# A change to a kernel

A Trainium2 kernel in raw Bass. Each change is traced through the code before it is run; then its result is given, and at the end why.

## The inputs

From the reference program:

~~~python
D_MODEL = 1024
BATCH = 1
SEQ = 512
DEPTH = 2
GRID_W = 64
CTX_LEN = 256
N_MIXERS = 4
ROPE_BASE = 10000.0
NORM_EPS = 1e-6
NEG_INF = -1e30
Q_BLOCK = 128
NA_HEADS = 16
NA_HEAD_DIM = D_MODEL // NA_HEADS
NA_WIN_ROWS = 8
NA_WIN_COLS = 16
RW_HEAD = 64
RW_HEADS = D_MODEL // RW_HEAD
RW_DECAY_LORA = 64
RW_ICLR_LORA = 64
RW_GATE_LORA = 128
RW_GN_EPS = 64e-5
MLA_HEADS = 16
MLA_Q_RANK = 384
MLA_KV_RANK = 256
MLA_NOPE = 64
MLA_ROPE = 32
MLA_V = 64
SWA_Q_HEADS = 16
SWA_KV_HEADS = 4
SWA_GROUP = SWA_Q_HEADS // SWA_KV_HEADS
SWA_HEAD_DIM = 64
SWA_WINDOW = 128
N_EXPERTS = 16
EC_CAPACITY = 2
D_FF_EXPERT = 1024
N_BRANCHES = 4
BRANCH_WIDTH = 256
HEAD_DIM = 64
N_HEADS = BRANCH_WIDTH // HEAD_DIM
N_IDX_HEADS = 4
IDX_DIM = 32
TOPK_MAX = 256
CONV_WIDTH = 3
CHUNK = 128
N_GROUPS = 4
GROUP_DIM = BRANCH_WIDTH // N_GROUPS
PLE_DIM = 256
ROPE_THETA = 10000.0
EPS = 1e-6
IDX_W_SCALE = (N_IDX_HEADS * IDX_DIM) ** -0.5
IN_COLS = sum(IN_SPLITS)
_first_inputs = second_inputs
def setup_inputs(seed=0):
    out = dict(first_inputs(seed))
    for name, value in second_inputs(seed + 1).items():
        if name != "x":
            out[name + "_2"] = value
    return out
def setup_inputs(seed=0):
    import zlib
    import numpy as np
    out = dict(_drawn_inputs(seed))
    spreads = {}
    factors = {'na_q_g': 5.042, 'na_k_g': 4.19, 'rw_w1': 2.711, 'rw_w2': 2.807, 'rw_ln_b': 7.849}
    for name, (base, spread) in spreads.items():
        noise = np.random.default_rng([zlib.crc32(name.encode()), seed]).standard_normal(out[name].shape)
        drawn = base * np.exp(spread * noise) if base else spread * noise
        out[name] = jnp.asarray(drawn.astype(out[name].dtype))
    for name, factor in factors.items():
        out[name] = (out[name] * factor).astype(out[name].dtype)
    return out
~~~

## The kernel

This version passes the check below. Parts that the changes do not touch are left out, as marked.

~~~python
import itertools
from contextlib import ExitStack
import concourse.bass as bass
import numpy as np
from concourse import mybir
from concourse.alu_op_type import AluOpType as ALU
F32 = mybir.dt.float32
I32 = mybir.dt.int32
F32R = mybir.dt.float32r
ACT = mybir.ActivationFunctionType
AX = mybir.AxisListType.X
MUL, ADD, SUB, MAX = ALU.mult, ALU.add, ALU.subtract, ALU.max
D = 1024
# ... lines 14 to 30 left out
    def at(self, *event):
        return self.sem, (self.table[event] if self.counted else self.table.get(event, 0))
# ... lines 33 to 37 left out
    def wait_ge(self, sem, value):
        if self.e is not None and value > self.made.get(id(sem), 0):
            self.made[id(sem)] = value
            self.e.wait_ge(sem, value)
# ... lines 42 to 93 left out
        before, self.empty[b] = self.empty[b], emptied
# ... lines 95 to 104 left out
    def __init__(self, P, name, slots, rounded=None):
# ... lines 106 to 126 left out
    return plain, P.sb(shape, F32R, name=name + "r", ctx=ctx)
# ... lines 128 to 132 left out
        self.P, self.ring, self.name, self.w, self.pooled = P, ring, name, w, pool
# ... lines 134 to 153 left out
        return (self.P.pool if m in self.pooled else self.P.dve).at('low', m, *self.name)
# ... lines 155 to 226 left out
    P.ident = P.sb([128, 128], name="ident")
    P.mhalf = P.sb([128, 16], name="mhalf")
# ... lines 229 to 235 left out
def bc(row, parts=128):
    return row.partition_broadcast(parts)
# ... lines 238 to 250 left out
def pe_dense(P, e, stage, ring, loads, groups, lhs, emptied, nk=8, widths=None):
# ... lines 252 to 276 left out
    P.modT = P.sb([128, 2, 48, 2], name="modT")
    P.amod = P.sb([128, 2, 2, 8, 2], name="amod")
    P.arow, P.grow = [], []
def mod_products(P, ctx):
    P.pcol = P.sb([128, 128], name="pcol", ctx=ctx)
    P.cz = P.sb([128, 8, 32], name="cz", ctx=ctx)
def mod_rows(P, ctx, n=2):
    P.arow.append(P.sb([128, n, 128], name="arow", ctx=ctx))
def gate_rows(P, ctx):
    P.grow.append(P.sb([8, 2, 256], name="grow", ctx=ctx))
# ... lines 287 to 885 left out
def moe(P, I, l, mod, srcs, acc, cap, nr, name, before, order, stored):
# ... lines 887 to 889 left out
    with ExitStack() as c:
        raw = P.sb([128, nr, 2, 1024], name="raw", ctx=c)
        xinT = P.sb([128, 8, 16, 96 if two else 64], name="xinT", ctx=c)
        affT = P.sb([16, 2, nch * 128], name="affT", ctx=c) if two else acc[0:16, 4, :].rearrange("p (a t) -> p a t", a=2)
# ... lines 894 to 899 left out
        moe_route(P, I, l, srcs, acc, cap, name, before, order, stored, chunks, nch, H, late, xinT, affT[:, 0], affT[:, 1], pix, bcc, *slots)
        moe_experts(P, I, l, mod, srcs, acc, name, chunks, nch, H, late, xinT, affT[:, 0], affT[:, 1], pix, bcc, *slots)
class Quarters:
    def __init__(self, P, I, l, name, raw, woven):
        self.P, self.name, self.raw, self.nr = P, name, raw, raw.shape[1]
# ... lines 905 to 915 left out
def moe_route(P, I, l, xs, x, cap, name, before, order, stored, chunks, nch, H, late, xinT, affT, posn, pix, bcc, posr, wslot, idr):
# ... lines 917 to 951 left out
    def pe(e):
# ... lines 953 to 996 left out
        row = lambda m: pe_ada_turn(P, e, 16 + m)
        block(0)
        for m in range(3):
            block(m + 1)
            row(m)
        places(chunks[0])
        block(4)
        row(3)
# ... lines 1005 to 1007 left out
        for gi, (s, ch, e0, ne, cp) in enumerate(groups):
# ... lines 1009 to 1011 left out
            for k in range(8):
# ... lines 1013 to 1019 left out
                if gi == 0 and k in (1, 4, 7):
                    block(5 + k // 3)
                    row(4 + k // 3)
# ... lines 1023 to 1028 left out
            if gi == 0:
                row(7)
# ... lines 1031 to 1236 left out
def moe_experts(P, I, l, mod, srcs, acc, name, chunks, nch, H, late, xinT, affT, posn, pix, bcc, posr, wslot, idr):
    two = len(srcs) == 2
    d = ExitStack()
    hid = P.sb([128, 512], name="hid", ctx=d) if two else acc[:, 4, 0:512]
# ... lines 1241 to 1243 left out
        S = [P.sb([128, 2, 512], F32R, name="S", ctx=d) for _ in range(2)]
# ... lines 1245 to 1248 left out
        S = [sel[:, 1:3], hl[:, 1, 0].rearrange("p (n m) -> p n m", n=2)]
    Yw = P.sb([128, 512], name="Yw", ctx=d) if two else acc[:, 4, 512:1024]
    gl = P.sb([128, 2, 512], name="gl", ctx=d) if two else acc[:, 5, :].rearrange("p (e n) -> p e n", e=2)
# ... lines 1252 to 1267 left out
    def pe(e):
# ... lines 1269 to 1272 left out
        for what, *a in plan:
# ... lines 1274 to 1375 left out
            elif what == 'scatter':
# ... lines 1377 to 1386 left out
                for n in range(2):
                    b, free = P.banks.take(k_('scatter', g, i, n), (P.dve, name, 'acc', g, i, n))
                    for f in free:
                        e.wait_ge(*f)
                    if i < 4:
                        terms = [(pr, pt) for pr in sorted({pair(ex) for ex in GROUPS[g]}) for pt in range(2)]
                        for pr, pt in terms:
                            ins = e.matmul(P.psum[:, b, :], S[pr][:, n, i * 128:(i + 1) * 128], Y[pr][:, n, pt, :], (pr, pt) == terms[0], (pr, pt) == terms[-1])
# ... lines 1395 to 1452 left out
    def dve(e):
        fence(P, e, k_('route'))
        for what, *a in plan:
# ... lines 1456 to 1509 left out
            elif what == 'scatter':
# ... lines 1511 to 1515 left out
                for n in range(2):
                    e.wait_ge(*P.pe.at(name, 'scatter', g, i, n))
                    if g:
                        e.wait_ge(*P.dve.at(name, 'acc', g - 1, i, n))
                    e.tensor_tensor(acc[:, i, cols(n)], acc[:, i, cols(n)], P.bank(name, 'scatter', g, i, n), ADD).then_inc(*P.dve.inc(name, 'acc', g, i, n))
# ... lines 1521 to 1525 left out
    def sp(e):
# ... lines 1527 to 1536 left out
        for s, (src, ch) in enumerate(zip(srcs, chunks)):
            e.wait_ge(*P.pool.at(name, 'lowx', ch[-1]))
            e.dma_start(acc[:, ch[0]:ch[-1] + 1], src.rearrange("(c p) n -> p c n", p=128)).then_inc(*s_res[s].inc(name))
# ... lines 1540 to 1572 left out
def rwkv(P, I, mod, acc, accr, ready, xl, outs, ring, before):
    S = {n: P.dram([1024, 768], f"S{n}") for n in 'rkv'}
# ... lines 1575 to 1579 left out
    with ExitStack() as c:
# ... lines 1581 to 1585 left out
        with ExitStack() as h:
# ... lines 1587 to 1589 left out
            rw_norm(P, I, acc, ready, hT, xr, pv, stay, before)
            kk = acc[:].rearrange("p c n -> p (c n)").rearrange("p (k n) -> p k n", k=8)
            rw_project(P, I, acc, accr, ready, xl, ring, hT, hTr, xr, xrr, pv, stay, th, la, S, vd, gd, kk)
        rw_features(P, I, mod, ring, S, F, Tm, Ad, th, la, pv, Lm, bon, kk)
        V = P.sb([128, 6, D], name="V", ctx=c)
        sa = P.sb([128, 2, 32, 32], name="sa", ctx=c)
        sT = P.sb([128, 2, 32, 32], name="sT", ctx=c)
        R = Reader(P, I, acc, V, th, sa, sT, bon, gd, xl)
        loads = rw_scan(P, I, ring, F, Tm, Ad, Td, vd, Lm, th, la, acc, V, sa, sT, R)
        rw_readout(P, I, mod, outs, ring, acc, V, R, loads)
def rw_norm(P, I, acc, ready, hT, xr, pv, stay, before):
# ... lines 1601 to 1605 left out
    pr = P.sb([104, 128], name="rwpr", ctx=d)
# ... lines 1607 to 1614 left out
    def pe(e):
# ... lines 1616 to 1621 left out
        e.turn(P.psum[:, b, 0:104], pr[:], P.ident).then_inc(*P.pe.inc('rwpv'))
# ... lines 1623 to 1630 left out
    def act(e):
        fence(P, e, before)
        for c in range(6):
            e.wait_ge(*ready(c))
            e.wait_ge(*P.act.last())
            e.activation(junk, acc[:, c, :], ACT.Square, accum_out=ss[:, c:c + 1]).then_inc(*P.act.inc('rw', 'square', c))
# ... lines 1637 to 1647 left out
    def dve(e):
# ... lines 1649 to 1655 left out
        for c in range(6):
            e.wait_ge(*P.pool.at('rw', 'rs', c // 2))
            e.wait_ge(*ready(c))
            e.tensor_scalar(x[:, c, :], acc[:, c, :], rs[:, c:c + 1], None, MUL).then_inc(*P.dve.inc('rw', 'normed', c))
# ... lines 1660 to 1671 left out
    def sp(e):
        fence(P, e, before)
        for r, src in (((0, 48), I['rw_mix'][0].rearrange("s (k p) -> (s k) p", p=128)),
# ... lines 1675 to 1679 left out
            e.dma_start(pr[r[0]:r[1], :], src).then_inc(*s_pr.inc())
# ... lines 1681 to 1683 left out
def rw_project(P, I, acc, accr, ready, xl, ring, hT, hTr, xr, xrr, pv, stay, th, la, S, vd, gd, kk):
# ... lines 1685 to 1702 left out
    flat, flatr = (X[:].rearrange("p c n -> p (c n)").rearrange("p (i k t) -> p i k t", i=2, k=6) for X in (acc, accr))
# ... lines 1704 to 2010 left out
    def sp(e):
# ... lines 2012 to 2014 left out
        for c in range(4):
            e.wait_ge(*ready(c))
            e.dma_start(xl[c * 128:c * 128 + 128, :], acc[:, c, :]).then_inc(*s_xl.inc())
# ... lines 2018 to 2263 left out
READ = (('mean', 1), ('var', 1), ('mean', 2), ('var', 2), ('scale', 1), ('scale', 2), ('mix', 1), ('mix', 2), ('turn', 1), ('turn', 2))
class Reader:
    def __init__(self, P, I, y, V, th, sa, sT, bon, gd, xl):
        self.P, self.I, self.y, self.V, self.bon, self.gd, self.xl = P, I, y, V, bon, gd, xl
# ... lines 2268 to 2282 left out
    def act(self, e, what, c):
        P = self.P
        if what == 'mean':
            e.wait_ge(*P.dve.at('ycentred', c))
            e.wait_ge(*P.pool.at('row', 185))
# ... lines 2288 to 2290 left out
        if what == 'turn':
            e.wait_ge(*P.pe.at('rw_oT', c, 1))
            e.activation(self.V[:, c, 512:1024], P.bank('rw_oT', c, 1), ACT.Copy).then_inc(*P.act.inc('rw_oT', c, 1))
    def dve(self, e, what, c):
        P, y, hv, b16 = self.P, self.y[:, c, :], self.hv, self.b16
# ... lines 2296 to 2307 left out
        if what == 'scale':
# ... lines 2309 to 2312 left out
            for row, how in ((4, MUL), (5, ADD)):
                e.wait_ge(*P.dve.last())
                e.tensor_tensor(y, y, self.V[:, row, :], how).then_inc(*P.dve.inc('scaled', c) if row == 5 else P.dve.inc())
        if what == 'mix':
            e.wait_ge(*P.dve.at('scaled', c))
            e.wait_ge(*P.pool.at('bonus', c))
            e.tensor_tensor(y, y, self.V[:, c, :], ADD).then_inc(*P.dve.inc())
# ... lines 2320 to 2322 left out
        if what == 'turn':
            e.wait_ge(*P.pe.at('rw_oT', c, 0))
            e.tensor_copy(self.V[:, c, 0:512], P.bank('rw_oT', c, 0)).then_inc(*P.dve.inc('rw_oT', c, 0))
    def pool(self, e, what, c):
        P = self.P
        if what == 'mean':
            e.wait_ge(*P.sig("rwv_in").at('rw_scan'))
            e.tensor_tensor(self.hv(self.V[:, c, :]), self.hv(self.V[:, c, :]), self.b16(self.bon[:, c, :]), MUL).then_inc(*P.pool.inc('bonus', c))
# ... lines 2331 to 2335 left out
        P = self.P
# ... lines 2337 to 2340 left out
    def rows(self, e):
        P, I = self.P, self.I
        e.wait_ge(*P.pe.at('recur', 3))
        e.dma_start(self.V[:, 4, :], bc(I['rw_ln_g'][0])).then_inc(*self.s_lg.inc())
        e.dma_start(self.V[:, 5, :], bc(I['rw_ln_b'][0])).then_inc(*self.s_lg.inc('readout'))
        e.wait_ge(*P.pool.at('row', 185))
# ... lines 2347 to 2397 left out
            gram(r + 1, 2)
            blocks(r + 1)
        one(r)
        some(3 if r else 7)
        recur(r, 1, 'u')
        if more:
            gram(r + 1, 3)
        recur(r, 1, 's')
        recur(r, 1, 'y')
        some(3)
        one(r)
        if more:
            level(r + 1, 0)
            recur(r + 1, 0, 'x1')
            level(r + 1, 1)
        if r + 2 < 12:
            load_m(r + 2)
        if r in (2, 9):
            rows_in(r)
def rw_scan(P, I, ring, F, Tm, Ad, Td, vd, Lm, th, la, acc, V, sa, sT, R):
    d = ExitStack()
    y, dt_ = acc[:, 0:4], acc[:, 4].rearrange("p (z b n) -> p z b n", z=2, b=2)
    main = th[:, 128:640].rearrange("p (z n) -> p z n", z=2)
    own = th[:, 640:704].rearrange("p (b n) -> p b n", b=2)
    emm = P.sb([128, 2, 8, 12], name="emm", ctx=d)
    St = P.sb([128, 2, 8, 64], name="St", ctx=d)
    ar_ = P.sb([128, 3, 2, 4, 256], name="far", ctx=d)
    Z_ = P.sb([128, 2, 2, 8, 64], name="Z", ctx=d)
    Q = la[:, 512:768]
    X = la[:, 0:512]
    VU_ = P.sb([128, 2, 2, 2, 512], name="VU", ctx=d)
    spr = acc[:, 5, :]
    lent = [ring.load((P.pe, 'recur', 11)) for _ in range(3)]
    loads = [by_products(P, ring) for _ in range(2)]
    spare = [ring.whole(i).rearrange("p a b -> p (a b)") for i in lent]
    G_ = [P.sb([128, 2, 8, 256], name="GG", ctx=d)[:], spare[0].rearrange("p (z h n) -> p z h n", z=2, h=8)]
    bk_ = spare[1].rearrange("p (i z k t) -> p i z k t", i=2, z=2, k=4)
    tm_ = spare[2].rearrange("p (i z c n) -> p i z c n", i=2, z=2, c=2)
    s_c, s_v = P.sig("rwconst_in"), P.sig("rwv_in")
    s_f, s_t, s_d = [P.sig(f"f{i}_out") for i in range(3)], [P.sig(f"t{i}_out") for i in range(3)], [P.sig(f"dg{i}_out") for i in range(2)]
    square = lambda i: acc[:, i, :].rearrange("p (a b) -> p a b", a=32)
    A_of, T_of = (lambda n: sa[:, n % 2] if n else square(5)), (lambda n: sT[:, n % 2] if n else square(3))
    stored = [(s, 'all') for s in s_f + s_t + s_d] + [(P.sig(f"gate1{w}_out"), 'gate', 1, w) for w in range(2)]
    s_ar = [P.sig(f"ar{i}_in") for i in range(3)]
    s_bk = [P.sig(f"bk{i}_in") for i in range(2)]
    s_tm = [P.sig(f"tm{i}_in") for i in range(2)]
    s_sa = [P.sig(f"sa{i}_in") for i in range(6)]
    s_td = [P.sig(f"td{n}_out") for n in range(6)]
    s_vu = [P.sig(f"vu{i}_in") for i in range(2)]
    s_dt = P.sig("dt_in")
    step = lambda r: r // 2
    group = lambda r: r % 2
    chunk = lambda r, z: ORDER[z][step(r)]
    lat = lambda r: step(r) >= 2
    cut = lambda z, i: i if z == 0 else 1 - i
    half = lambda c: slice(64 * c, 64 * c + 64)
    ar = lambda r, z: ar_[:, r % 3, z]
    bk = lambda r, z: bk_[:, r % 2, z]
    tm = lambda r, z: tm_[:, r % 2, z]
    VU = lambda r, z: VU_[:, r % 2, z]
    pair = lambda c: slice(128 * c, 128 * c + 128)
    reads = lambda c: slice(192 * c, 192 * c + 64)
    keys = lambda c: slice(64 + 64 * c, 128 + 64 * c)
    bank_of = lambda z, k: slice(256 * z + 64 * k, 256 * z + 64 * k + 64)
    G = lambda r, z: G_[r % 2][:, z]
    Z = lambda r, z: Z_[:, r % 2, z]
    DT = lambda z: dt_[:, z, z]
    DZ = lambda z: dt_[:, z, 1 - z]
    walk = [[2 * n + cut(z, i) for n in ORDER[z] for i in range(2)] for z in range(2)]
    hd = lambda r, h: slice(group(r) * 512 + h * 64, group(r) * 512 + h * 64 + 64)
    sh = lambda h: slice(h * 64, h * 64 + 64)
    state = lambda r, z: St[:, z, 4 * group(r):4 * group(r) + 4, :]
    def couples(z):
        return [(b + 32 * z, b + 32 * (1 - z)) for b in (0, 64)]
    def row(u):
        n, i = divmod(u, 31)
        return n, i + 1, (n - 1 if i == 0 and n else None)
    def skip(*a):
        pass
    def solve_row(e, by, u):
# ... lines 2478 to 2484 stand in the diff
            e.wait_ge(*s_sa[n].at('sa', n))
            e.wait_ge(*P.pool.at('unit', n))
        e.wait_ge(*by.last())
        e.tensor_tensor(pr, a, b, MUL).then_inc(*by.inc())
        e.wait_ge(*by.last())
        e.tensor_tensor(Tv[:, i:32, 0:i], Tv[:, i:32, 0:i], pr, SUB).then_inc(*by.inc('row', u))
    def Tv_of(n):
        return T_of(n).rearrange("p a b -> p (a b)")
    def squares(e, n):
        for z in range(2):
            e.dma_start(A_of(n)[64 * z:64 * z + 64], Ad[z][:, ORDER[z][n], :].rearrange("(q i) s -> q i s", i=32)).then_inc(*s_sa[n].inc())
        s_sa[n].name('sa', n)
    def pe(e):
        def const():
            fence(P, e, 'rw_features', *stored)
        def gram(r, s):
            z, g = divmod(s, 2)
            e.wait_ge(*s_ar[r % 3].at('ar', r))
            e.wait_ge(*s_bk[r % 2].at('bk', r))
            banks = []
            for p in range(2):
                b, free = P.banks.take(('gram', r, s, p), (P.dve, 'gram', r, s, p))
                banks.append(b)
                for f in free:
                    e.wait_ge(*f)
            for i in range(2):
                for c in range(2):
                    cols = pair(c) if lat(r) else keys(c)
                    for p in range(2):
                        k = 2 * g + i
                        ins = e.matmul(P.psum[:, banks[p], i * 256 + cols.start:i * 256 + cols.stop], bk(r, z)[half(p), k, pair(c)], ar(r, z)[half(p), k, cols],
                                       (i, c) == (0, 0), True)
            ins.then_inc(*P.pe.inc('gram', r, s))
        def level(r, what):
            key = (('q5', 'z5')[what], r)
            b, free = P.banks.take(key, (P.act,) + key)
            if what == 0:
                e.wait_ge(*P.dve.at('gram', r, 3, 1))
                e.wait_ge(*P.dve.at('turned', r))
            else:
                e.wait_ge(*P.act.at('q5', r))
            for f in free:
                e.wait_ge(*f)
            for h in range(8):
                hs = slice(h * 32, h * 32 + 32)
                for lo, hi, z in [pair + (z,) for z in range(2) for pair in couples(z)]:
                    if what == 0:
                        c0 = (128 if hi < 64 else 64) + hi % 64
                        ins = e.matmul(P.psum[hi:hi + 32, b, hs], G(r, z)[lo:lo + 32, h, c0:c0 + 32], DT(z)[lo:lo + 32, hs], h == 0, True)
                    else:
                        ins = e.matmul(P.psum[lo:lo + 32, b, hs], Q[hi:hi + 32, hs], DZ(z)[hi:hi + 32, hs], h == 0, True)
            ins.then_inc(*P.pe.inc(*key))
        def entered(r, i):
            if i:
                e.wait_ge(*P.dve.at('state', r, 0))
            elif r >= 2:
                e.wait_ge(*P.dve.at('state', r - 2, 1))
            else:
                e.wait_ge(*P.dve.at('state0'))
        def recur(r, i, what):
            last = (step(r), i) == (5, 1)
            if what == 'x1':
                banks = []
                for p in range(2):
                    b, free = P.banks.take(('x', r, i, p), (P.dve, 'y', r, i) if lat(r) else (P.act, 'x', r, i), hold=True)
                    banks.append(b)
                    for f in free:
                        e.wait_ge(*f)
                e.wait_ge(*P.dve.at('gram', r, 3, 1))
                e.wait_ge(*s_vu[r % 2].at('vu', r))
                for turn in range(2):
                    if turn:
                        e.wait_ge(*P.pe.at('x1a', r, i))
                    for k in range(4):
                        for z in range(2):
                            c, p = cut(z, i), z ^ turn
                            h = 2 * k + p
                            out = P.psum[:, banks[p], bank_of(z, k)] if lat(r) else P.psum[half(1 - c), banks[p], bank_of(z, k)]
                            ins = e.matmul(out, G(r, z)[half(c), h, pair(c) if lat(r) else keys(c)], VU(r, z)[half(c), i, sh(h)],
                                           k == 0 and (turn == 0 or not lat(r)), False)
# ... lines 2565 to 2657 left out
    def dve(e):
        def const():
            fence(P, e, 'rw_features', *stored)
            e.memset(St[:], 0.0).then_inc(*P.dve.inc())
            e.tensor_tensor(emm[:, :, :, 0:11], Lm[:, :, :, 0:11], Lm[:, :, :, 1:12], ADD).then_inc(*P.dve.inc())
            e.wait_ge(*P.dve.last())
            e.tensor_tensor(emm[:, 0, :, 7], Lm[:, 0, :, 11], Lm[:, 0, :, 0], ADD).then_inc(*P.dve.inc())
            P.dve.name('state0')
        def solve(u):
            if u < 31:
                solve_row(e, P.dve, u)
        def gram(r, s):
            z, g = divmod(s, 2)
            if (r, s) == (0, 0):
                e.wait_ge(*s_c.at('rw_scan'))
            if r >= 2:
                e.wait_ge(*P.pe.at('recur', r - 2))
            e.wait_ge(*P.pe.at('gram', r, s))
            for p in range(2):
                h0 = 4 * g + p
                cols = slice(0, 256) if lat(r) else slice(64, 192)
                n = cols.stop - cols.start
                src = P.bank('gram', r, s, p).rearrange("p (h n) -> p h n", h=2)[:, :, cols]
                e.tensor_tensor(G(r, z)[:, h0:h0 + 3:2, cols], src, main[:, z, cols].unsqueeze(1).to_broadcast([128, 2, n]), MUL).then_inc(*P.dve.inc('gram', r, s, p))
        def blocks(r):
            e.wait_ge(*s_dt.at('dt', r))
            if r:
                e.wait_ge(*P.pe.at('z5', r - 1))
            else:
                e.wait_ge(*s_c.at('rw_scan'))
            for z in range(2):
                e.transpose(dt_[:, z, 1, :], dt_[:, z, 0, :]).then_inc(*P.dve.inc())
            P.dve.name('turned', r)
            if r >= 2:
                e.wait_ge(*P.pe.at('recur', r - 2))
            e.wait_ge(*P.dve.last())
            for z in range(2):
                e.tensor_tensor(Z(r, z).rearrange("p h (b n) -> p h b n", b=2),
                                DZ(z).rearrange("p (h n) -> p h n", h=8).unsqueeze(2).to_broadcast([128, 8, 2, 32]),
                                own.unsqueeze(1).to_broadcast([128, 8, 2, 32]), MUL).then_inc(*P.dve.inc())
            P.dve.name('blocks', r)
        def recur(r, i, what):
            if what == 's' and (step(r), i) != (5, 1):
                e.wait_ge(*P.pe.at('s', r, i))
                ks = slice(4 * group(r), 4 * group(r) + 4)
                e.tensor_tensor(St[:, :, ks, :], St[:, :, ks, :], P.bank('s', r, i).rearrange("p (z k i) -> p z k i", z=2, i=64), ADD).then_inc(*P.dve.inc('sum', r, i))
                e.wait_ge(*P.dve.last())
                e.wait_ge(*P.act.at('emm'))
                j = 2 * step(r) + i
                for z in range(2):
                    a = (walk[0][j] if j != 3 else 7) if z == 0 else walk[1][j + 1]
                    e.tensor_tensor(state(r, z), state(r, z), emm[:, z, ks, a:a + 1].to_broadcast([128, 4, 64]), MUL).then_inc(*P.dve.inc())
                P.dve.name('state', r, i)
            if what == 'y' and lat(r):
                e.wait_ge(*P.pe.at('y', r, i))
                for z in range(2):
                    seen, c = step(r) >= 4, half(cut(z, i))
                    if chunk(r, z) == 3 and not seen:
                        e.wait_ge(*s_td[0].at('td', 0))
                    for p in range(2):
                        yo = y[c, chunk(r, z), group(r) * 512:group(r) * 512 + 512].rearrange("p (k e i) -> p e k i", e=2, i=64)[:, p]
                        src = P.bank('x', r, i, p)[c, 256 * z:256 * z + 256].rearrange("p (k i) -> p k i", i=64)
                        if seen:
                            e.tensor_tensor(yo, yo, src, ADD).then_inc(*P.dve.inc())
                        else:
                            e.tensor_copy(yo, src).then_inc(*P.dve.inc())
                P.dve.name('y', r, i)
        rw_scan_order(const, skip, skip, skip, gram, blocks, skip, recur, solve, lambda *r: R.dve(e, *r), skip)
        P.end('rw_scan', P.dve)
    def pool(e):
        def const():
            fence(P, e, 'rw_features', *stored)
        def solve(u):
            n, i, whole = row(u)
            if i == 1 and n < 6:
                Tv = T_of(n)
                if n == 0:
                    e.wait_ge(*P.dve.at('features', 15))
                if n >= 3:
                    e.wait_ge(*s_td[n - 2].at('td', n - 2))
# ... lines 2738 to 2745 stand in the diff
                    e.wait_ge(*P.pool.last())
                    for z in range(2):
                        e.dma_start(Td[z][ORDER[z][n]].rearrange("h (d n) -> (h d) n", d=4), Tv_of(n)[64 * z:64 * z + 64]).then_inc(*s_td[n].inc())
                    s_td[n].name('td', n)
                    if n < 4:
                        squares(e, n + 2)
        rw_scan_order(const, skip, skip, skip, skip, skip, skip, skip, solve, lambda *r: R.pool(e, *r), skip)
        P.end('rw_scan', P.pool)
    def sp(e):
        def const():
            fence(P, e, 'rw_features', *stored)
            e.dma_start(main, I['rw_main'].rearrange("z p n -> p z n")).then_inc(*s_c.inc())
            e.dma_start(own, I['rw_own'].rearrange("p (b n) -> p b n", b=2)).then_inc(*s_c.inc('rw_scan'))
        def solve(u):
            n, i, whole = row(u)
            if whole == 0:
                e.wait_ge(*P.dve.at('row', 30))
                for z in range(2):
                    e.dma_start(Td[z][ORDER[z][0]].rearrange("h (d n) -> (h d) n", d=4), Tv_of(0)[64 * z:64 * z + 64]).then_inc(*s_td[0].inc())
                s_td[0].name('td', 0)
            if i == 1 and n == 0:
                e.wait_ge(*P.dve.at('features', 15))
                for s in s_d:
                    e.wait_ge(*s.at('all'))
                for m in range(3):
                    squares(e, m)
        def load(r):
            f = slice(group(r) * 512, group(r) * 512 + 512)
            if r >= 2:
                e.wait_ge(*P.pe.at('gram', r - 2, 3))
            if r >= 3:
                e.wait_ge(*P.pe.at('recur', r - 3))
            for z in range(2):
                src = {nm: F[nm, z][f, chunk(r, z) * 128:chunk(r, z) * 128 + 128].rearrange("(k p) t -> p k t", p=128) for nm in 'arbk'}
                e.dma_start(ar(r, z)[:, :, 64:192], src['a']).then_inc(*s_ar[r % 3].inc())
                e.dma_start(bk(r, z)[:, :, 64:192], src['k']).then_inc(*s_bk[r % 2].inc())
                for c in range(2):
                    if lat(r):
                        e.dma_start(ar(r, z)[:, :, reads(c)], src['r'][:, :, half(c)]).then_inc(*s_ar[r % 3].inc())
                    e.dma_start(bk(r, z)[:, :, reads(c)], src['b'][:, :, half(c)]).then_inc(*s_bk[r % 2].inc())
            s_ar[r % 3].name('ar', r)
            s_bk[r % 2].name('bk', r)
        def load_m(r):
            f = slice(group(r) * 512, group(r) * 512 + 512)
            if r >= 2:
                e.wait_ge(*P.pe.at('recur', r - 2))
            for z in range(2):
                for c in range(2):
                    t = slice(chunk(r, z) * 128 + 64 * c, chunk(r, z) * 128 + 64 * c + 64)
                    e.dma_start(VU(r, z)[half(c), cut(z, c), :], vd[t, f]).then_inc(*s_vu[r % 2].inc())
                    e.dma_start(tm(r, z)[half(c), c, :], Tm['b', z][t, f]).then_inc(*s_tm[r % 2].inc())
                    e.dma_start(tm(r, z)[half(1 - c), c, :], Tm['k', z][t, f]).then_inc(*s_tm[r % 2].inc())
            s_tm[r % 2].name('tm', r)
            s_vu[r % 2].name('vu', r)
        def rows_in(r):
            if r == 2:
                ring.fetch(e, loads[0], I['rw_w_o'][0][:, 0:512])
                e.dma_start(V[:, 0:4], vd[0:512, :].rearrange("(c p) n -> p c n", p=128)).then_inc(*s_v.inc('rw_scan'))
            else:
                R.rows(e)
        def load_t(r):
            e.wait_ge(*s_td[step(r)].at('td', step(r)))
            if r:
                e.wait_ge(*P.pe.at('z5', r - 1))
                e.wait_ge(*P.dve.at('blocks', r - 1))
            for z in range(2):
                src = Td[z][ORDER[z][step(r)]][group(r) * 8:group(r) * 8 + 8].rearrange("h (p s) -> p h s", p=128)
                for c in range(2):
                    e.dma_start(dt_[half(1 - c), z, 0, :].rearrange("p (h s) -> p h s", h=8), src[half(c)]).then_inc(*s_dt.inc())
            s_dt.name('dt', r)
        rw_scan_order(const, load, load_m, load_t, skip, skip, skip, skip, solve, lambda *r: R.sp(e, *r), rows_in)
    P.stage(pe, act, dve, pool, sp)
    d.close()
    return loads
def rw_readout(P, I, mod, outs, ring, acc, V, R, loads):
    d = ExitStack()
    gt = P.sb([128, D], name="gt", ctx=d)
    tmp = P.sb([128, 2, 512], name="tmp", ctx=d)
    s_gt, s_out = P.sig("rwgt_in"), [P.sig(f"rw_out{c}") for c in range(4)]
    xh, xl = (P.sb([128, 4, D], F32R, name=n, ctx=d) for n in ('oh', 'ol'))
# ... lines 2826 to 2832 left out
    def pe(e):
        fence(P, e, 'rw_scan')
        def product(c, n):
# ... lines 2836 to 2843 left out
            for k in range(8 if (c, n) in plain else 0):
                ins = e.matmul(P.psum[:, b, :], rows(V, k), ring.tile(i)[:, k, :], k == 0, k == 7)
# ... lines 2846 to 2864 left out
    def act(e):
# ... lines 2866 to 2870 left out
        def high_of(c):
            e.wait_ge(*P.dve.at('rw_oT', c, 0))
            e.wait_ge(*P.act.at('rw_oT', c, 1))
            e.activation(xh[:, c], V[:, c, :], ACT.Copy).then_inc(*P.act.inc('rw_oh', c))
# ... lines 2875 to 2884 left out
        for c in (1, 2, 3, 0):
            e.wait_ge(*P.dve.at('rw_res', c, 1))
            e.wait_ge(*P.act.last())
            e.activation(acc[:, 5, :], acc[:, c, :], ACT.Square, accum_out=P.rn[:, c:c + 1]).then_inc(*P.act.inc('moe1', 'square', c))
        P.end('rw_readout', P.act)
    def dve(e):
        fence(P, e, 'rw_scan')
        def low_of(c):
            e.wait_ge(*P.act.at('rw_oh', c))
            e.tensor_tensor(xl[:, c], V[:, c, :], xh[:, c].bitcast(F32), SUB).then_inc(*P.dve.inc('rw_ol', c))
# ... lines 2895 to 2907 left out
        for m, (c, n) in enumerate(order):
# ... lines 2909 to 2917 left out
            e.tensor_tensor(acc[:, c, ns], acc[:, c, ns], tmp[:, m % 2, :], ADD).then_inc(*P.dve.inc('rw_res', c, n))
# ... lines 2919 to 2936 left out
    def sp(e):
# ... lines 2938 to 2943 left out
        for c, n in order:
            if n == 1:
                e.wait_ge(*P.dve.at('rw_res', c, 1))
                e.dma_start(outs[0][c * 128:c * 128 + 128, :], acc[:, c, :]).then_inc(*s_out[c].inc('rw', c))
# ... lines 2948 to 2994 left out
        self.P, self.cs = P, cs
# ... lines 2996 to 3002 left out
        P = self.P
# ... lines 3004 to 3008 left out
        P, a, k, pf = self.P, self.a, self.k, self.pf
# ... lines 3010 to 3031 left out
        self.P, self.I, self.l, self.k_, self.x, self.hT, self.h, self.xh, self.xl, self.W = P, I, l, k_, x, hT, h, xh, xl, W
# ... lines 3033 to 3036 left out
        P, k_ = self.P, self.k_
# ... lines 3038 to 3147 left out
def h_mix(P, I, l, k_, W, cs, N, xh, xl, o, aV, qkT, iT, big, fc, tok, madd, out):
# ... lines 3149 to 3152 left out
    pr = P.sb([12, 128], name="hpr", ctx=d)
# ... lines 3154 to 3167 left out
    def pe(e):
# ... lines 3169 to 3219 left out
        def columns():
# ... lines 3221 to 3224 left out
            e.turn(P.psum[:, b, 0:12], pr[:], P.ident).then_inc(*P.pe.inc(*k_('pc')))
# ... lines 3226 to 3290 left out
    def dve(e):
# ... lines 3292 to 3355 left out
        def spatial():
# ... lines 3357 to 3362 left out
            for i in G4:
                V = tok[:, i, 512:768]
                e.wait_ge(*P.pool.at(*k_('bn', i)))
                e.wait_ge(*P.dve.last())
                e.tensor_scalar(V, V, bn[:, i, 6:7], bn[:, i, 0:1], SUB, MUL).then_inc(*P.dve.inc())
                e.wait_ge(*P.dve.last())
                e.tensor_tensor(V, V, lnp[:, 0, :], MUL).then_inc(*P.dve.inc())
                e.wait_ge(*P.dve.last())
                e.tensor_tensor(V, V, lnp[:, 1, :], ADD).then_inc(*P.dve.inc(*k_('ln', i)))
# ... lines 3372 to 3407 left out
    def pool(e):
# ... lines 3409 to 3411 left out
        e.dma_start(pr[0:6, :], I['conv_w_2'][l].rearrange("j (k p) -> (j k) p", p=128)).then_inc(*s_pr.inc())
        e.dma_start(pr[6:8, :], I['conv_b_2'][l].rearrange("(k p) -> k p", p=128)).then_inc(*s_pr.inc())
        e.dma_start(pr[8:12, :], I['b_spatial_2'][l]).then_inc(*s_pr.inc(*k_('pc')))
# ... lines 3415 to 3500 left out
        for u, kind, bq, s, before, step in order:
# ... lines 3502 to 3538 left out
        for u, kind, bq, s, before, step in order:
# ... lines 3540 to 3580 left out
        for u, kind, bq, s, before, step in order:
# ... lines 3582 to 3625 left out
        for u, kind, bq, s, before, step in order:
# ... lines 3627 to 4054 left out
        P = Prog(nc, ctx)
# ... lines 4056 to 4061 left out
        P.rn = P.sb([128, 8], name="mrn")
# ... lines 4063 to 4092 left out
    arrays, I = {}, {}
    for name, a in host.items():
        arrays[f"in_{name}_dram"] = a
        I[name] = nc.dram_tensor(f"in_{name}_dram", a.shape, _mybir.dt.from_np(a.dtype), kind="ExternalInput").ap()
# ... lines 4097 to 4100 left out
~~~

## The check

Each version is built for the chip and then run in the instruction-level simulator with its race detector on. The run must end, and the outputs must be finite and agree with the reference within bounds. A version can fail by a data race, a semaphore race, a deadlock, NaN or inf, wrong values, a read of memory that it has not written, or a refusal by the build. The simulator fills memory that was never written with NaN and refuses most reads of bytes that still belong to an earlier tile.

## Change 1, to the kernel above

~~~diff
--- before.py
+++ after.py
@@ -2478,7 +2478,7 @@
         n, i, whole = row(u)
         Av, Tv = A_of(n), T_of(n)
         m = 32 - i
-        pr = (spr if n else acc[:, 2, :])[:, 0:m * i].rearrange("p (r j) -> p r j", r=m)
+        pr = (acc[:, 2, :] if n == 0 else V[:, 5, :] if n == 1 else spr)[:, 0:m * i].rearrange("p (r j) -> p r j", r=m)
         a = Av[:, i:32, i - 1:i].to_broadcast([128, m, i])
         b = Tv[:, i - 1:i, 0:i].to_broadcast([128, m, i])
         if i == 1:
@@ -2738,8 +2738,6 @@
                 e.memset(Tv, 0.0).then_inc(*P.pool.inc())
                 e.wait_ge(*P.pool.last())
                 e.memset(Tv.rearrange("p a b -> p (a b)")[:, 0:1024:33], 1.0).then_inc(*P.pool.inc('unit', n))
-            if u == 31:
-                e.wait_ge(*P.dve.at('row', 30))
             if 31 <= u < 186:
                 solve_row(e, P.pool, u)
                 if i == 31:
~~~

### Trace

1. Hunk 1 (`solve_row`): scratch `pr` was `acc[:, 2, :]` for n = 0 and `spr` = `acc[:, 5, :]` for n ≥ 1. It becomes `acc[:, 2, :]` for n = 0, `V[:, 5, :]` for n = 1, and `spr` for n ≥ 2. Hunk 2 (pool `solve`): the block `if u == 31: e.wait_ge(*P.dve.at('row', 30))` goes. The buffers concerned are acc rows 2, 3 and 5 and V row 5; the events are DVE 'row' 30, `s_sa[n]` and `s_td[n]`.

2. Row numbering: `row(u)` gives `divmod(u, 31)`. u = 0..30 is n = 0, i = 1..31, on DVE. u = 31 is n = 1, i = 1, on Pool; u = 61 is n = 1, i = 31; u = 62 is n = 2, i = 1; u = 185 is n = 5, i = 31. The Pool branch covers `31 <= u < 186`.

3. Shape: m·i = (32 − i)·i peaks at 16·16 = 256 fp32, and `V[:, 5, :]` has D = 1024 per partition. `V` is a parameter of `rw_scan`, allocated before the call as [128, 6, 1024] in SBUF. GpSimd may use SBUF operands, so the new operand is legal, and no tile is added.

4. Is anything unwritten read from V row 5? `e.tensor_tensor(pr, a, b, MUL)` writes exactly the view that the following SUB reads, with `e.wait_ge(*by.last())` between. No stale byte is consumed.

5. Who else uses V row 5? `R.rows` loads `rw_ln_b` into `self.V[:, 5, :]` after `P.pe.at('recur', 3)`. r = 3 has step 1. `load_t(3)` waits `s_td[1].at('td', 1)`, a store Pool issues after `P.pool.last()` at u = 61. Then `blocks(3)` waits 'dt' 3, and the recurrence of r = 3 uses those blocks; the exact lines in PE for the x2/u parts are left out, but `level(3, 0)` waits 'turned' 3, which follows dt 3. The new scratch is finished by then. The load at r = 2 touches only `V[:, 0:4]`.

6. Could V row 5 still belong to something of the preceding stages? Pool's `const` runs `fence(P, e, 'rw_features', *stored)` first. The body of `fence` is left out; the printed call names the previous stage and its stores, and shows no gap.

7. What did the removed wait protect? `A_of(0)` is `square(5)`, a view of the whole of `acc[:, 5, :]`. DVE reads it in every row 0..30: `a = Av[:, i:32, i - 1:i]`. `spr` is the same `acc[:, 5, :]`. With the wait, every Pool write of `spr` followed DVE's row 30. For n = 1 the scratch has moved to V, so rows 31..61 no longer touch acc row 5 and need no such wait.

8. Does n = 2 have its own order behind DVE's row 30? At u = 62 Pool writes `spr[:, 0:31]`, elements 0..30 of acc row 5. Its `if i == 1 and n < 6` block waits `P.dve.at('features', 15)` only for n = 0, which Pool never executes, and waits `s_td[n - 2]` only for n ≥ 3. The memsets are on `sT[:, 0]`. In `solve_row` the waits are `s_sa[2].at('sa', 2)`, `P.pool.at('unit', 2)` and `by.last()`, where `by` is Pool.

9. Might `s_sa[2]` carry the order indirectly? SP issues `squares(e, m)` for m = 0, 1, 2 at u = 0, after 'features' 15 and the `s_d` stores. SP reaches its own `P.dve.at('row', 30)` wait only at u = 31. So 'sa' 2 precedes that wait and says nothing of DVE rows 0..30.

10. Might rows 31..61 carry it? u = 31 waits `s_sa[1]`, also from SP at u = 0. At u = 61 Pool waits only for itself, issues the td 1 store and `squares(e, 3)`, which writes `sa[:, 1]`. None of these involves DVE or 'td' 0. In the scan order Pool's other callbacks are skips except `R.pool`, readout work for finished y; its 'mean' wait is on the `rwv_in` load issued at r = 2. The placement of solves in `rw_scan_order` is left out, yet no printed wait before u = 62 names DVE.

11. The same write also overlaps the load of `A_of(0)`; Pool never waits `s_sa[0]` itself.

12. Later trips: n = 3 waits 'td' 1, from Pool itself; again nothing of DVE. `T_of(0)` in acc row 3 is stored by SP behind its own wait, untouched. No wait lost its producer, so no deadlock arises; removing a wait cannot add a cycle.

13. Weighing: the V row 5 scratch closes. The first fault met is Pool's u = 62 write to acc row 5 against DVE's reads for rows 0..30, with nothing ordering them. If timing overlapped, values would also be wrong, but the unordered pair exists on every schedule. Forecast: a data race.

Verdict before the run: it fails with a data race (chance of passing: 10 in 100).

### Result

The version failed with a data race.

~~~text
RaceCondition: Single-core race (core 0)
WRITE(mx_13) without proper synchronization with prior op READ(mx_13) which is DVE instruction #1128, but this WRITE is only synchronized with DVE instructions through #1124.
Prior Instruction I-25407 : DVE TensorTensor wait:S[dve_done]>=1063 out=[dt.float32@mx_13_set+2048:[[6144, 128], [1, 31]]] in=[dt.float32@mx_13_set+5152:[[6144, 128], [32, 31]], dt.float32@mx_13_set+3072:[[6144, 128], [0, 31], [1, 1]]] op=AluOpType.mult  update:S[dve_done]++1
Current Instruction I-29206 :  PL TensorTensor wait:S[pool_done]>=174 out=[dt.float32@mx_13_set+5120:[[6144, 128], [1, 60]]] in=[dt.float32@sa_137_set+65:[[2048, 128], [32, 30], [0, 2]], dt.float32@sT_138_set+32:[[2048, 128], [0, 30], [1, 2]]] op=AluOpType.mult  update:S[pool_done]++1
~~~

## Trying a fix

Steps 7, 8 and 13 found it: DVE I-25407 reads mx_13 from +5152 (`A_of(0)`, row 0); Pool I-29206 writes 60 elements from +5120 (`spr`, row 63), ordered only through DVE #1124, not #1128. Pool needs DVE's row 30 before row 62, its first `spr` write.

~~~diff
--- before.py
+++ after.py
@@ -2739,4 +2739,6 @@
                 e.wait_ge(*P.pool.last())
                 e.memset(Tv.rearrange("p a b -> p (a b)")[:, 0:1024:33], 1.0).then_inc(*P.pool.inc('unit', n))
+            if u == 62:
+                e.wait_ge(*P.dve.at('row', 30))
             if 31 <= u < 186:
                 solve_row(e, P.pool, u)
~~~

The wait covers every DVE read of `A_of(0)`, and through DVE's own `s_sa[0]` wait the load of that square. Rows 31 to 61 keep their freedom on V row 5. DVE's row 30 depends on nothing from Pool's row 62, so no cycle appears. The remaining risk is an earlier or left-out use of V row 5; the printed load waits for a recurrence behind 'td' 1, which makes that small. Chance of passing: 88 in 100.

The patched version passed the check.

The run confirms that the wait at `u == 62` closes the reported pair and that no second fault was hidden behind it; the patched version was not run on a chip. The patch cures the fault and keeps the V row 5 scratch. It gives up the overlap of Pool's rows from 62 on with DVE's rows 0 to 30. No run tested the `pr` hunk alone. The try's sentence "Pool needs DVE's row 30 before row 62" asks for more than the bytes do. DVE reads elements 0 to 255, all that `spr` covers, only in rows 0 to 6, and every row has its own event. A wait on `P.dve.at('row', 6)` at `u == 62` would therefore order those reads and, through DVE's `s_sa[0]` wait, the load; that version was not run.

## Why change 1 failed

The deciding rule is that two engines on shared bytes, at least one of them writing, need an order between them; it is in the message and in the Trainium skill's architecture page. Before the change, `if u == 31: e.wait_ge(*P.dve.at('row', 30))` put all of Pool's scratch writes after DVE's reads.

On a chip nothing orders the pair either. Pool scratch reaches at most element 255, which only u = 0..6 reads, so DVE would have to lag far; actual corruption is not run.

The trace in hindsight. The forecast was right. Steps 7 and 9 decided it, with the waits that step 8 lists for u = 62. Step 13 is false where it sets "Pool's u = 62 write to acc row 5 against DVE's reads": that write covers elements 0..30 and the lowest DVE read is element 32, so the first overlap with a read is u = 63. Step 8 is false: "only for n = 0, which Pool never executes"; Pool's block runs at u = 0, before `if 31 <= u < 186`. Step 10's "no printed wait before u = 62 names DVE" is therefore false too: `P.dve.at('features', 15)` does, though it precedes row 0. Step 11's overlap with the load was not reported; the patched version orders it through DVE too. Steps 5, 6 and 10 lean partly on left-out lines; the patched version retains the V row 5 scratch and settles that doubt for the checker.

To carry over. When scratch is moved for one trip and a wait dropped, check the later trips that still use the old buffer. Compute element ranges to find which trip first overlaps the other engine's reads.
